# A change to a kernel

A Trainium2 kernel in raw Bass. Each change is traced through the code before it is run; then its result is given, and at the end why.

## The inputs

From the reference program:

~~~python
D_MODEL = 1024
BATCH = 1
SEQ = 256
DEPTH = 1
DEC_BATCH = 8
DEC_SEQ = 1
PAST_LEN = 1024
PAGE_SIZE = 128
HEAD_DIM = 64
A_HEADS = 8
A_WIDTH = A_HEADS * HEAD_DIM
A_DECAY_RANK = 64
A_ICLR_RANK = 64
A_GATE_RANK = 128
A_GN_EPS = 64e-5
B_HEADS = 8
B_KV_HEADS = 2
B_GROUP = B_HEADS // B_KV_HEADS
B_WIDTH = B_HEADS * HEAD_DIM
KV_WIDTH = B_KV_HEADS * HEAD_DIM
CMP_BLOCK = 32
CMP_HIDDEN = 128
SEL_BLOCK = 64
SEL_RATIO = SEL_BLOCK // CMP_BLOCK
TOP_N = 16
WINDOW = 512
Q_BLOCK = 128
FORCE_SCORE = 1e4
N_BUCKETS = 32
MAX_EXACT = N_BUCKETS // 2
MAX_DISTANCE = 1024
N_EXPERTS = 32
TOP_K = 4
D_FF = 1024
SWIGLU_ALPHA = 1.702
SWIGLU_LIMIT = 7.0
MOE_CHUNK = 128
NORM_EPS = 1e-6
NEG_INF = -1e30
A_COLS = (A_WIDTH, A_WIDTH, A_WIDTH, A_DECAY_RANK, A_ICLR_RANK, A_GATE_RANK)
A_PROJ = 3 * A_WIDTH + A_DECAY_RANK + A_ICLR_RANK + A_GATE_RANK
B_PROJ = B_WIDTH + 6 * KV_WIDTH + 3 * B_HEADS
GATE_PROJ = 2 * D_MODEL
MIX_COLS = (A_PROJ, B_PROJ, GATE_PROJ)
~~~

The reference program's inputs, by name, type and shape:

~~~text
x_prompt: float32 [1, 256, 1024]
x_sample: float32 [8, 1, 1024]
cache_cmp_kv: float32 [1, 80, 128, 2, 2, 64]
cache_sel_kv: float32 [1, 80, 128, 2, 2, 64]
state_win_kv: float32 [1, 8, 512, 2, 2, 64]
state_rwkv: float32 [1, 8, 8, 64, 64]
state_rwkv_shift: float32 [1, 8, 1792]
page_table: int32 [8, 8]
norm_attn: float32 [1, 1024]
w_in: float32 [1, 1024, 5144]
mu_shift: float32 [1, 1792]
w0: float32 [1, 512]
w_decay_up: float32 [1, 64, 512]
a0: float32 [1, 512]
w_iclr_up: float32 [1, 64, 512]
w_gate_up: float32 [1, 128, 512]
k_k: float32 [1, 512]
k_a: float32 [1, 512]
r_k: float32 [1, 8, 64]
ln_x_w: float32 [1, 512]
ln_x_b: float32 [1, 512]
pe_cmp_k: float32 [1, 32, 64]
pe_cmp_v: float32 [1, 32, 64]
w_cmp_k1: float32 [1, 2048, 128]
w_cmp_k2: float32 [1, 128, 64]
w_cmp_v1: float32 [1, 2048, 128]
w_cmp_v2: float32 [1, 128, 64]
rel_bias: float32 [32, 8]
w_br_a: float32 [1, 512, 1024]
w_br_b: float32 [1, 512, 1024]
w_out: float32 [1, 1024, 1024]
norm_ffn: float32 [1, 1024]
w_router: float32 [1, 1024, 32]
b_router: float32 [1, 32]
w_up: float32 [1, 32, 1024, 2048]
b_up: float32 [1, 32, 2048]
w_down: float32 [1, 32, 1024, 1024]
b_down: float32 [1, 32, 1024]
norm_final: float32 [1024]
~~~

## The kernel

This version passes the check below. Parts that the changes do not touch are left out, as marked.

~~~python
import math
from contextlib import ExitStack
import numpy as np
import concourse.bass as bass
from concourse import mybir
F32 = mybir.dt.float32
BF16 = mybir.dt.bfloat16
I32 = mybir.dt.int32
U32 = mybir.dt.uint32
ALU = mybir.AluOpType
ACT = mybir.ActivationFunctionType
AX = mybir.AxisListType.X
P = 128
# ... lines 14 to 23 left out
CH = 64
# ... lines 25 to 29 left out
NEXP, TOPK, FF = 32, 4, 1024
# ... lines 31 to 34 left out
MORE = 16
NCHUNK = NEXP + MORE
# ... lines 37 to 43 left out
def shape_constants():
# ... lines 45 to 51 left out
    masks = np.concatenate([np.eye(P), same / HD, same] + [np.tile(m, (2, 1)) for m in small], 1).astype(f)
# ... lines 53 to 56 left out
    bucket = np.where(dist < 16, dist, np.minimum(16 + (ratio * f(16)).astype(np.int32), 31))
# ... lines 58 to 74 left out
    tok = (P * np.arange(3)[None, :, None] + i[:, None, None]) + np.zeros((1, 1, TOPK), int)
    dest = np.stack([2 * tok + 1, 2 * (TOPK * tok + np.arange(TOPK)) + 1], -1).astype(f)
    pick = (np.arange(NEXP)[:, None] == np.arange(NEXP + 1)[None, :]).astype(f)
    return masks, carry, hot, cmp_seen, cols, samples, numbers, rank, dest, pick
def build(nc, a, o, scratch):
    ctx = ExitStack()
    with ctx:
# ... lines 82 to 91 left out
        def sb(stack, name, shape, dt=F32, side=None):
            return stack.enter_context(nc.sbuf_tensor(name, shape, dt, side=side))
        def at(name, shape, place, dt=F32):
            return nc.alloc_sbuf_tensor_at(name, shape, dt, offset=place)
# ... lines 96 to 106 left out
        psum = ctx.enter_context(nc.psum_tensor("bank", [P, 8, 512], F32))
        banks = [psum[:, i, :] for i in range(8)]
        masks = sb(ctx, "masks", [P, 3 * P + 11 * CH])
        ident, mean_m, ones_m = (masks[:, P * j:P * j + P] for j in range(3))
        id_m, low_m, up_m, upi_m, level0T_m, *level_m = (masks[:, 3 * P + CH * j:3 * P + CH * j + CH] for j in range(11))
        prm = sb(ctx, "prm", [P, NPRM])
        gain = sb(ctx, "ffn_gain", [P, D])
        R = {}
        after = P
        for name, cols_ in (("wr", KD * NEXP), ("num", 2 * P + 1), ("rk", 2 * P), ("br", NEXP), ("dest", 3 * TOPK * 2)):
            R[name] = masks[:, after:after + cols_]
            after += cols_
        R["wr"], R["rk"] = R["wr"].rearrange("p (c n) -> p c n", n=NEXP), R["rk"].rearrange("p (c n) -> p c n", n=P)
        R["dest"] = R["dest"].rearrange("p (t k j) -> p t k j", t=3, k=TOPK)
        R["in"] = sem("route_consts_in", True)
        R["gcol"] = sb(ctx, "gain_columns", [P, 4, 2])
        x = sb(ctx, "x", [P, 3, D])
        top_w = sb(ctx, "top_w", [P, 3, TOPK])
        src_row = sb(ctx, "src_row", [P, NCHUNK], U32)
        slot_tw = sb(ctx, "slot_tokens", [P, NCHUNK, 2])
# ... lines 127 to 129 left out
        PAIR = 4 * 4 * FF
        BASE = nc.sbuf_base
        LINE = 512
        DEAD = -(-(BASE + 4 * (NT - MT + 12) * T + 4 * 4 * HD) // LINE) * LINE
        SPARE = DEAD + 3 * PAIR
        SEL = SPARE + 21 * LINE
        TEMPS = SEL + 5 * PAIR
        pairs = [at(f"ring{i}", [P, 2, 2 * FF], z) for i, z in enumerate(
            [DEAD, DEAD + PAIR, DEAD + 2 * PAIR, SEL + 4 * PAIR] + [SEL + PAIR * i for i in range(4)])]
        ninth = at("ring_ninth", [P, 2, 2 * FF], TEMPS)
        ring_in = {2 * i: sem(f"ring_in{i}", True) for i in range(8)}
        def slot_of(k):
            return pairs[k // 2][:, k % 2, :]
        def upper_weights(sp, e, parts):
            for q in parts:
                sp.dma_start(pairs[q][:], a["w_up"][0][e, 256 * q:256 * q + 256, :].rearrange("(p c) n -> p c n", c=2)).then_inc(ring_in[2 * q], 16)
        def lower_weights(sp, e):
            for j in range(2):
                slot = 8 + 4 * e + 2 * j
                sp.dma_start(pairs[slot // 2][:], a["w_down"][0][e, 512 * j:512 * j + 512, :].rearrange("(p b c) n -> p b (c n)", b=2, c=2)).then_inc(ring_in[slot], 16)
        bias_rows, bias_picks = at("ex_bias", [2 * NEXP, 3 * FF], BASE + 16384), at("ex_pick", [2 * NEXP, NEXP + 1], BASE + 28672)
# ... lines 151 to 171 left out
        def cmp_piece(pool, p):
            src = a["cache_cmp_kv"][0].rearrange("n (q s r) a g d -> (n q s) (r a g d)", q=4, s=8)
            for t in range(2):
                pool.indirect_dma_start(C["raw"][p][:, t, :], None, src,
                                        bass.IndirectOffsetOnAxis(ap=C["idx"][:, p, t:t + 1], axis=0)).then_inc(C["raw_in"][p], 16)
        def cmp_weights(sp, dst, late, done, paced=False):
            for i, name in enumerate("kv"):
                for g, gs in enumerate(halves_of):
                    if paced and i + g:
# ... lines 181 to 189 stand in the diff
        def rwkv():
            C["w1"], C["w2"] = sb(front, "w_cmp1", [P, 2, 16, P]), sb(front, "w_cmp2", [P, 2, HD])
            C["idx"] = sb(front, "block_rows", [P, 8, 2], U32)
            C["gate_w"] = C["w1"][:].rearrange("p a b c -> p (a b c)").rearrange("p (r k n) -> p r k n", r=2, k=KD)
            C["gate_in"] = [sem(f"gate_w_in{i}", True) for i in range(2)]
            C["hT"] = sb(front, "hT", [P, KD, T])
            xf = x[:].rearrange("p a b -> p (a b)")
            late = gT[:].rearrange("p a b -> p (a b)")
            C["raw"] = [z.rearrange("p (t c) -> p t c", t=2) for z in (xf[:, 0:2048], late[:, 0:2048])]
# ... lines 199 to 202 left out
            C["sS"] = late[:, 2048:4096].rearrange("p (i j) -> p i j", j=HD)
# ... lines 204 to 218 left out
        def project(ps, ar, q, wc, av, br, vt, ktt, r, k, v):
            with nc.Block() as block, ExitStack() as st:
# ... lines 221 to 246 left out
                prmT, pv, hTp, hT_ok = sem("prm_turned"), sem("prev_turned"), sem("h_turned"), sem("h_ready")
# ... lines 248 to 261 left out
                def _(sp):
# ... lines 263 to 265 left out
                    sp.dma_start(masks[:], a["c_masks"]).then_inc(const_in, 16)
# ... lines 267 to 376 left out
                def _(dve):
# ... lines 378 to 401 left out
                    tt_(hT[:, :, TP:T], banks[7][:, NA_T * TS:(NA_T + KD) * TS].rearrange("p (k t) -> p k t", t=TS),
                        prm[:, PRM["norm_attn"]:PRM["norm_attn"] + KD].unsqueeze(2).to_broadcast([P, KD, TS]), ALU.mult).then_inc(hs_ok, 1)
# ... lines 404 to 459 left out
                    for p in range(8):
                        ts_(C["idx"][:, p, :], pages[:], 32.0, cols8[:, p:p + 1], ALU.mult, ALU.add).then_inc(C["idx_ok"], 1)
# ... lines 462 to 470 left out
                def _(pe):
# ... lines 472 to 475 left out
                    nc.tensor.transpose(banks[6][:, 0:NPRM], rows[:, :], ident[0:NPRM, 0:NPRM]).then_inc(prmT, 1)
# ... lines 477 to 566 left out
        def rwkv_chunks(ar, q, bk, wc, av, br, vt, ktt, r, v):
            with nc.Block() as block, ExitStack() as st:
# ... lines 569 to 706 left out
                def _(pe):
# ... lines 708 to 775 left out
                    def added(lo, lh, rh, start, ok):
# ... lines 777 to 1323 left out
        def attend_samples(sel, qg, yb, B1, sc_, sel_in, br_in):
            with nc.Block() as block, ExitStack() as st:
# ... lines 1326 to 1351 left out
                sexp, ptd, pte_a, pte_d, pv, y_ok, yt, ybt, ybe = (
                    sem("s_" + n) for n in ("exp", "p_turned", "pT_act", "pT_dve", "pv", "y_ready", "y_turned", "yb_turned", "yb_ready"))
# ... lines 1354 to 1396 left out
                def _(dve):
# ... lines 1398 to 1407 left out
                    for u in range(0, 20, 2):
# ... lines 1409 to 1416 left out
                        if u == 8:
# ... lines 1418 to 1420 left out
                            nc.vector.tensor_copy(sc4[:], sc[:][:, None, :].to_broadcast([P, 4, 32])).then_inc(cp_ok, 1)
# ... lines 1422 to 1468 left out
                def _(pe):
# ... lines 1470 to 1517 left out
                    for gi in range(6):
# ... lines 1519 to 1523 left out
                        if gi == 3:
                            pe.wait_ge(cp_ok, 1)
                            mmul(banks[3][:, 128:160], group, sc[:], start=True, stop=True)
                            nc.tensor.transpose(banks[3][:, 2 * P:3 * P], sc4[:].rearrange("p a b -> p (a b)"), ident).then_inc(impd, 1)
# ... lines 1528 to 1531 left out
                    for i in range(8):
                        mm = nc.tensor.transpose(banks[4 + i // 4][:, P * (i % 4):P * (i % 4) + P], ss[:, P * i:P * i + P], ident)
# ... lines 1534 to 1539 left out
                    for i in range(4):
                        mm = nc.tensor.transpose(banks[6][:, P * i:P * i + P], sw[:, P * i:P * i + P], ident)
# ... lines 1542 to 1556 left out
                    for g, gs in enumerate(halves_of):
                        mm = mmul(banks[3 + g][gs, 0:P], y[:], ident, start=True, stop=True)
                    mm.then_inc(yt, 1)
        def merge(sel, br_in):
            with nc.Block() as block, ExitStack() as st:
                mix = at("mixed", [P, KD, T], SPARE)
# ... lines 1563 to 1565 left out
                xT, part, fold, wr = M["xT"], M["part"], M["fold"], R["wr"]
# ... lines 1567 to 1571 left out
                root_w = at("table_of_root", [P, 1], TEMPS)
# ... lines 1573 to 1576 left out
                def _(sp):
# ... lines 1578 to 1583 left out
                    for dst, src in ((gain[:], bass.AP(a["norm_final"].tensor, 0, [[0, P], [1, D]])),
                                     (R["gcol"][:], a["norm_ffn"][0].rearrange("(q p c) -> p q c", q=4, c=2)),
                                     (R["br"], bass.AP(a["b_router"].tensor, 0, [[0, P], [1, NEXP]])),
                                     (R["wr"], a["w_router"][0].rearrange("(c p) n -> p c n", p=P)),
                                     (R["num"], a["c_numbers"]), (R["rk"], a["c_rank"]), (R["dest"], a["c_dest"])):
                        sp.dma_start(dst, src).then_inc(R["in"], 16)
# ... lines 1590 to 1598 left out
                def _(pool):
# ... lines 1600 to 1602 left out
                    pool.wait_ge(R["in"], 16 * 7)
# ... lines 1604 to 1606 left out
                def _(act):
                    nc.scalar.activation(root_w[:], ident[:, 0:1], ACT.Sqrt)
# ... lines 1609 to 1614 left out
                def _(dve):
                    step = stepper(dve, dve_chain)
                    tt_, stt = nc.vector.tensor_tensor, nc.vector.scalar_tensor_tensor
                    nc.vector.tensor_scalar(twice, ident, 2.0, None, ALU.mult).then_inc(twice_ok, 1)
                    nc.vector.memset(fold[:, NEXP:2 * NEXP], 1.0 / (NEXP * D))
                    for g in range(4):
                        gs = slice(NEXP * g, NEXP * g + NEXP)
                        nc.vector.tensor_copy(fold[gs, 0:NEXP], ident[gs, gs])
# ... lines 1623 to 1628 left out
                    dve.wait_ge(R["in"], 16 * 7)
                    tt_(wr[:], wr[:], prm[:, PRM["norm_ffn"]:PRM["norm_ffn"] + KD].unsqueeze(2).to_broadcast([P, KD, NEXP]), ALU.mult).then_inc(wr_ok, 1)
# ... lines 1631 to 1636 left out
                def _(pe):
# ... lines 1638 to 1668 left out
                    for m in range(KD):
                        gs = slice(NEXP * (m % 4), NEXP * (m % 4) + NEXP)
                        pe.wait_ge(sqd, m + 1)
                        mm = mmul(banks[3][gs, 0:T], R["rk"][:, 1, 0:NEXP], sqT[:, m, :], start=(m < 4), stop=(m >= 4))
                    mm.then_inc(partd, 1)
                    filled(banks[7], 1)
        B, S = {}, {}
        def expert_buffers():
            front.close()
            sb(moe, "ex_all", [P, (TEMPS - BASE) // 4])
            work = at("ex_work", [P, 8, 512], BASE)
            B["bias"], B["pick"] = bias_rows, bias_picks
            for name, shape, dt, place in (("pick_up", [2 * NEXP, SLOTS], F32, BASE + 28832), ("pick_down", [2 * NEXP, SLOTS], F32, BASE + 29088),
                                           ("si", [P, 1], U32, BASE + 29344), ("tw", [P, 2], F32, BASE + 29376),
                                           ("iota", [P, 3 * P], F32, SPARE), ("back", [P, 3 * P], F32, SPARE + 1536)):
                B[name] = at("ex_" + name, shape, place, dt)
            for i, name in enumerate(("h", "g", "lin", "sig", "y", "xg")):
                B[name] = work[:, i]
            for i, name in enumerate(("xT", "hT")):
                B[name] = work[:, 6 + i].rearrange("p (a b) -> p a b", a=4)
# ... lines 1689 to 1695 stand in the diff
            row_banks = [banks[i] for i in (0, 1, 2, 3, 7, 0)]
            xT, lparts, fold = M["xT"], M["part"], M["fold"]
            wr, br, num, rk, dest = (R[z] for z in ("wr", "br", "num", "rk", "dest"))
            ss, top_d = sb(st, "ffn_ss", [P, 3]), sb(st, "top_below", [P, 3, TOPK])
            lg = sb(st, "logits", [P, 3, NEXP])
            top, topi, topf = sb(st, "top8", [P, 3, 8]), sb(st, "top8_i", [P, 3, 8], U32), sb(st, "top8_f", [P, 3, 8])
# ... lines 1702 to 1705 left out
            tmp = sb(st, "route_tmp", [P, NEXP])
            part, slot, ocol, first = (sb(st, "rt_" + n, [P, 3, TOPK]) for n in ("part", "slot", "ocol", "first"))
            cell = at("cells", [P, 3, TOPK, 2, NEXP], SPARE + 3072)
            more_cell = at("more_cells", [P, 3, TOPK, 2, MORE], SPARE + 3072)
            ohr, xeq = at("one_hot_times", [P, 3, TOPK, NEXP], SPARE + 6144), at("extra_hit", [P, 3, TOPK, MORE], SPARE + 7680)
            own = at("first_rows", [P, 3, SLOTS], SPARE + 7680)
# ... lines 1712 to 1717 stand in the diff
            wl, upto = sb(st, "over_w", [1, MORE, NEXP]), sb(st, "over_upto", [1, NEXP])
            warm = sb(st, "table_of_exp", [P, 1])
            ss_ok, more_chain = Signal("ss_cleared"), Signal("rt_more_step")
            ms, root, h_ok, td, te, lgd, rkd = (sem("rt_" + n) for n in (
                "ms", "root", "h_ready", "turned", "x_ready", "logits", "ranks"))
            more_ok, more_tab, more_rows = (sem("rt_more_" + n) for n in ("cells", "table", "rows"))
            own_ok, first_d, first_ok = (sem("rt_first_" + n) for n in ("pick", "summed", "rows"))
            rst_ok, msd, asg_ok, mxr, ex, cell_ok, tab = (sem("rt_" + n) for n in (
                "rms_ready", "mean_squares", "assigned_ready", "below_ready", "exp", "cells_ready", "table"))
            def sp_routes(sp):
                sp.wait_ge(S["routes_done"], 1)
                sp.dma_start(ninth[:], a["w_up"][0][1, 0:256, :].rearrange("(p c) n -> p c n", c=2)).then_inc(S["ninth_in"], 16)
            def act_routes(act):
                act.wait_ge(ms, 2)
                nc.scalar.activation(ss[:], ss[:], ACT.Sqrt).then_inc(root, 1)
                nc.scalar.activation(warm[:], ident[:, 0:1], ACT.Exp)
                def rows_out(i):
# ... lines 1735 to 1740 left out
                    if i % 2:
                        t0 = TILES[t][0]
                        act.wait_ge(h_ok, i + 1)
                        act.dma_start(scratch["h"][t0:t0 + n, :], h[0:n, t, :]).then_inc(S["rows_stored"], 16)
# ... lines 1745 to 1752 left out
            def dve_routes(dve):
# ... lines 1754 to 1771 left out
                tt_(top_d[:], top[:, :, 0:TOPK], top[:, :, 0:1].to_broadcast([P, 3, TOPK]), ALU.subtract).then_inc(mxr, 1)
                step(nc.vector.tensor_copy(topf[:], topi[:]))
                step(tt_(oh[:], num[:, 0:NEXP].unsqueeze(1).unsqueeze(1).to_broadcast([P, 3, TOPK, NEXP]), topf[:, :, 0:TOPK].unsqueeze(3).to_broadcast([P, 3, TOPK, NEXP]), ALU.is_equal))
                red(asg[:], oh[:].rearrange("p t k e -> p t e k"), axis=AX).then_inc(asg_ok, 1)
                step(tt_(cell[:, :, :, 0, 0:NEXP], oh[:], dest[:, :, :, 0].unsqueeze(3).to_broadcast([P, 3, TOPK, NEXP]), ALU.mult))
# ... lines 1777 to 1779 left out
                step(tt_(top_w[:], top_w[:], tsum[:].unsqueeze(2).to_broadcast([P, 3, TOPK]), ALU.mult))
                step(tt_(cell[:, :, :, 1, 0:NEXP], oh[:], top_w[:].unsqueeze(3).to_broadcast([P, 3, TOPK, NEXP]), ALU.mult))
                dve.wait_ge(rkd, 1)
                step(nc.vector.tensor_copy(rank[:, 0:2, :].rearrange("p a b -> p (a b)"), banks[5][:, 0:64]))
                step(nc.vector.tensor_copy(rank[0:TS, 2, :], banks[5][0:TS, 64:96]))
                for t in range(3):
                    ts_(own[:, t, :], num[:, P:P + SLOTS], rank[:, t, 0:1], asg[:, t, 0:1], ALU.is_equal, ALU.mult).then_inc(own_ok, 1)
                step(tt_(ohr[:], oh[:], rank[:].unsqueeze(2).to_broadcast([P, 3, TOPK, NEXP]), ALU.mult))
# ... lines 1788 to 1795 stand in the diff
                step(nc.vector.tensor_copy(cnt[:], banks[5][:, 96:128]))
                step(ts_(extra[:], cnt[:], float(SLOTS), None, ALU.is_gt))
                for full in range(2, 5):
                    step(stt(extra[:], cnt[:], float(SLOTS * full), extra[:], ALU.is_gt, ALU.add))
# ... lines 1800 to 1807 stand in the diff
                step(nc.vector.tensor_copy(upto[:], base[0:1, :]))
                step(tt_(base[:], base[:], extra[:], ALU.subtract))
                for t in range(3):
                    step(ts_(B["iota"][:, P * t:P * t + P], num[:, 0:P], 2.0, float(2 * P * t + 1), ALU.mult, ALU.add))
                step(tt_(wl[:], upto[:].unsqueeze(1).to_broadcast([1, MORE, NEXP]),
                         num[0:1, 0:MORE].unsqueeze(2).to_broadcast([1, MORE, NEXP]), ALU.is_le))
                step(red(ov[:, MORE:2 * MORE], wl[:], axis=AX))
# ... lines 1815 to 1820 stand in the diff
                    ins = nc.vector.tensor_tensor(B["xT"][:, :, gs], bank.rearrange("p (k s) -> p k s", k=4)[:, :, gs],
                                                  R["gcol"][:, 2 * g:2 * g + 2].rearrange("p q c -> p (q c)").unsqueeze(2).to_broadcast([P, 4, SLOTS]), ALU.mult)
                ins.then_inc(S["xT_ready"], 1)
            def table_rows(step, bank, first_col, n, signal):
                b7 = bank[:, 0:2 * n].rearrange("p (a b) -> p a b", a=2)
                cols = slice(first_col, first_col + n)
                step(nc.vector.tensor_scalar(empty[:, cols], b7[:, 0, :], 0.0, 1e6, ALU.is_equal, ALU.mult))
                step(nc.vector.scalar_tensor_tensor(rows_f[:, cols], b7[:, 0, :], num[:, 2 * P:2 * P + 1], empty[:, cols], ALU.add, ALU.add))
                step(nc.vector.tensor_copy(slot_tw[:, cols, :].rearrange("p c j -> p j c"), b7))
                nc.vector.tensor_copy(src_row[:, cols], rows_f[:, cols]).then_inc(signal, 1)
            def dve_routes_more(dve):
# ... lines 1832 to 1834 left out
                step(tt_(ohr[:], oh[:], base[:].unsqueeze(1).unsqueeze(1).to_broadcast([P, 3, TOPK, NEXP]), ALU.mult))
                step(red(ocol[:], ohr[:], axis=AX))
                step(ts_(part[:], rki[:], float(SLOTS), None, ALU.is_ge))
                step(ts_(first[:], rki[:], float(SLOTS), None, ALU.is_lt))
                for full in range(2, 5):
                    step(stt(part[:], rki[:], float(SLOTS * full), part[:], ALU.is_ge, ALU.add))
                step(stt(slot[:], part[:], -float(SLOTS), rki[:], ALU.mult, ALU.add))
                step(stt(ocol[:], part[:], -1.0, ocol[:], ALU.add, ALU.add))
                step(stt(ocol[:], first[:], -100.0, ocol[:], ALU.mult, ALU.add))
                last = lambda ap, n: ap.unsqueeze(3).to_broadcast([P, 3, TOPK, n])
                step(tt_(xeq[:], num[:, 0:MORE].unsqueeze(1).unsqueeze(1).to_broadcast([P, 3, TOPK, MORE]), last(ocol[:], MORE), ALU.is_equal))
                for j in range(2):
                    step(tt_(more_cell[:, :, :, j, :], xeq[:], last(top_w[:] if j else dest[:, :, :, 0], MORE), ALU.mult))
                for t in range(3):
                    tt_(hit[:, t], num[:, P:2 * P].unsqueeze(1).to_broadcast([P, TOPK, P]), slot[:, t].unsqueeze(2).to_broadcast([P, TOPK, P]),
                        ALU.is_equal).then_inc(more_ok, 1)
                dve.wait_ge(more_tab, 1)
                table_rows(step, banks[7], NEXP, MORE, more_rows)
                dve.wait_ge(more_rows, 1)
            def pool_routes(pool):
                pool.wait_ge(S["rows_stored"], 48)
# ... lines 1856 to 1858 left out
            def pe_routes_more(pe):
                for i in range(12):
                    if i % TOPK == 0:
                        pe.wait_ge(more_ok, i // TOPK + 1)
                    n = TILES[i // TOPK][1]
                    mm = nc.tensor.matmul(banks[7][:, 0:2 * MORE], hit[0:n, i // TOPK, i % TOPK, :], more_cell[0:n, i // TOPK, i % TOPK].rearrange("p a b -> p (a b)"),
                                          start=(i == 0), stop=(i == 11))
                mm.then_inc(more_tab, 1)
            def pe_routes(pe):
                mmul = nc.tensor.matmul
                for lo, signal in ((1, msd), (0, lgd)):
                    for t, (t0, n) in enumerate(TILES):
                        mm = mmul(banks[4 + lo][0:n, NEXP * t:NEXP * t + NEXP], lparts[:, lo, t0:t0 + n],
                                  fold[:, NEXP * lo:NEXP * lo + NEXP], start=True, stop=True)
                    mm.then_inc(signal, 1)
                filled(banks[6], 2)
                for i in range(6):
                    t0, n = TILES[i // 2]
                    if i == 5:
                        pe.wait_ge(h_ok, 1)
                    for j in range(4):
                        mm = nc.tensor.transpose(row_banks[i][0:n, P * j:P * j + P], xT[:, 4 * (i % 2) + j, t0:t0 + n], ident)
                    mm.then_inc(td, 1)
                pe.wait_ge(asg_ok, 1)
                for t, (t0, n) in enumerate(TILES):
                    for u in range(t + 1):
                        nu = TILES[u][1]
                        mmul(banks[5][0:n, 32 * t:32 * t + 32], rk[0:nu, 0 if u == t else 1, 0:n], asg[0:nu, u, :], start=(u == 0), stop=(u == t))
# ... lines 1887 to 1893 stand in the diff
                    for g in range(2):
# ... lines 1895 to 1904 stand in the diff
                pe.wait_ge(first_ok, 1)
# ... lines 1906 to 1913 stand in the diff
                expert_tiles(B, S, st, *route(st))
            moe.close()
        def halves(table):
            return table.rearrange("t (c d) -> (t c) d", c=2)
        def expert_tiles(B, S, st, sp_routes, pool_routes, act_routes, dve_routes, pe_routes, gains, dve_routes_more, pool_routes_more, pe_routes_more):
            early_banks = ((2, 7), (2, 4), (0, 2), (0, 3), (1, 5), (1, 6))
            late_banks = ((2, 4), (2, 2), (0, 3), (0, 5), (1, 0), (1, 1))
# ... lines 1921 to 1923 left out
            names = ("w", "x_in", "x_turned", "xT", "up", "g", "lin", "sig", "l", "h", "h_turned", "hT", "down", "y_ready", "comb", "idx", "pick", "tw", "back", "added")
            w_in, x_in, x_turned, xT_ready, up_done, g_ready, lin_ready, sig_ready, l_ok, h_ready, h_turned, hT_ready, \
                down_done, y_ready, comb_ok, idx, pick_ok, tw_read, back_ok, added = (sem("more_" + n) for n in names)
# ... lines 1927 to 1930 left out
            sq, ms, root, y_ok = (sem("fin_" + n) for n in ("squares", "ms", "root", "y_ready"))
# ... lines 1932 to 1934 left out
            def each(eng, tile, count=None, routes_more=None):
                with eng.If((more_of(eng) if count is None else count) > 0):
                    if routes_more is not None:
# ... lines 1938 to 1941 left out
            with nc.Block() as block:
                @block.sync
                def _(sp):
                    sp_routes(sp)
                    def up(e, wait, parts=range(4), first_free=False):
                        for q in parts:
                            if first_free and q == 0:
                                sp.wait_ge(S["up_used"], 1)
                            elif wait and q < 3:
                                sp.wait_ge(S["up_used"], 3 * (e - 1) + q + 1)
                            elif wait:
                                sp.wait_ge(S["up_done"], e)
                            sp.dma_start(pairs[q][:],
                                         a["w_up"][0][bass.ds(e, 1), 256 * q:256 * q + 256, :].rearrange("e (p c) n -> (e p) c n", c=2)
                                         ).then_inc(ring_in[2 * q], 16)
                    def down(e, half, wait):
                        for j in range(2):
                            slot = 8 + 4 * half + 2 * j
                            if wait and j < 1:
                                sp.wait_ge(S["down_used"], 1 * (e - 2) + j + 1)
                            elif wait:
                                sp.wait_ge(S["down_done"], e - 1)
                            sp.dma_start(pairs[slot // 2][:],
                                         a["w_down"][0][bass.ds(e, 1), 512 * j:512 * j + 512, :].rearrange("e (p b c) n -> (e p) b (c n)", b=2, c=2)
                                         ).then_inc(ring_in[slot], 16)
                    up(1, True, (1, 2, 3))
                    up(2, True, first_free=True)
                    down(2, 0, True)
                    up(3, True)
                    down(3, 1, True)
                    with sp.Fori(2, NEXP // 2) as pair:
                        for half in range(2):
                            up(2 * pair + half, True)
                            down(2 * pair + half, half, True)
                    def further(c, e, first):
                        if not first:
                            sp.wait_ge(down_done, c)
# ... lines 1979 to 1982 left out
                    sp.wait_ge(S["down_done"], NEXP)
# ... lines 1984 to 1992 left out
                def _(pool):
                    step = stepper(pool, pool_chain)
                    last_row = pool.to_reg(2 * T - 1)
                    def gather(e, n, wait):
                        if wait:
                            pool.wait_ge(S["x_in"], 16 * (e - 1))
                        nc.gpsimd.tensor_copy(B["si"][:], src_row[:, bass.ds(e, 1)]).then_inc(S["idx"], 1)
                        pool.wait_ge(S["idx"], n)
                        if wait:
# ... lines 2002 to 2007 left out
                    pool.wait_ge(S["table_read"], 1)
# ... lines 2009 to 2011 left out
                    def further(c, e, first):
                        nc.gpsimd.tensor_copy(B["si"][:], src_row[:, bass.ds(c + NEXP, 1)]).then_inc(idx, 1)
                        pool.wait_ge(idx, c + 1)
# ... lines 2015 to 2023 left out
                def _(act):
                    act_routes(act)
                    def turned_h(e):
                        act.wait_ge(S["h_turned"], e + 1)
                        nc.scalar.activation(B["hT"][:].rearrange("p a b -> p (a b)"), banks[7][:], ACT.Copy).then_inc(S["hT_ready"], 1)
# ... lines 2029 to 2031 left out
                    def rows(e, wait):
                        act.wait_ge(S["down_done"], e + 1)
                        if wait:
                            act.wait_ge(S["comb"], 3 * e)
                        nc.scalar.activation(B["y"][:], banks[4][:], ACT.Copy).then_inc(S["y_ready"], 1)
# ... lines 2037 to 2053 left out
                    copy = lambda dst, bank: nc.scalar.activation(dst, bank[:], ACT.Copy)
                    def further(c, e, first):
                        act.wait_ge(g_ready, c + 1)
                        nc.scalar.activation(B["sig"][:], B["g"][:], ACT.Sigmoid, scale=1.702).then_inc(sig_ready, 1)
                        act.wait_ge(h_turned, c + 1)
                        copy(B["hT"][:].rearrange("p a b -> p (a b)"), banks[7]).then_inc(hT_ready, 1)
                        act.wait_ge(down_done, c + 1)
                        copy(y[:], banks[4]).then_inc(y_ready, 1)
                    each(act, further)
                    nc.scalar.activation(root_in[:], ident[:, 0:1], ACT.Sqrt)
# ... lines 2064 to 2077 left out
                def _(dve):
# ... lines 2079 to 2083 left out
                    def back(e):
                        nc.vector.tensor_copy(B["tw"][:], slot_tw[:, bass.ds(e, 1), :].rearrange("p c j -> p (c j)")).then_inc(S["tw_read"], 1)
                        dve.wait_ge(S["tw_read"], e + 1)
                        nc.vector.tensor_scalar(B["back"][:], B["iota"][:], B["tw"][:, 0:1], B["tw"][:, 1:2], ALU.is_equal, ALU.mult).then_inc(S["back_ready"], 1)
                    def adds(e, wait, to):
                        if wait:
                            dve.wait_ge(S["added"], 6 * e)
                        for i, (t, bank) in enumerate(to):
                            n = TILES[t][1]
                            dve.wait_ge(S["comb"], 3 * e + i // 2 + 1)
                            dst = x[0:n, t, 512 * (i % 2):512 * (i % 2) + 512]
                            nc.vector.tensor_tensor(dst, banks[bank][0:n, :], dst, ALU.add).then_inc(S["added"], 1)
                    def pick_upper(e):
                        nc.vector.tensor_copy(B["pick_up"][:], B["pick"][:, bass.ds(e, 1)].to_broadcast([2 * NEXP, SLOTS])).then_inc(S["pick_up"], 1)
                    def pick_lower(e):
                        dve.wait_ge(S["down_done"], e)
                        nc.vector.tensor_copy(B["pick_down"][:], B["pick"][:, bass.ds(e, 1)].to_broadcast([2 * NEXP, SLOTS])).then_inc(S["pick_down"], 1)
                    def tile(e):
                        dve.wait_ge(S["up_done"], e + 1)
                        nc.vector.tensor_scalar(g[:], banks[0][:], 7.0, None, ALU.min).then_inc(S["g_ready"], 1)
                        nc.vector.tensor_scalar(lin[:], banks[1][:], 7.0, -7.0, ALU.min, ALU.max).then_inc(S["u_read"], 1)
                        dve.wait_ge(S["g_ready"], e + 1)
                        dve.wait_ge(S["u_read"], e + 1)
# ... lines 2107 to 2111 left out
                    back(0)
                    dve.wait_ge(S["rows_stored"], 48)
# ... lines 2114 to 2119 left out
                    back(1)
# ... lines 2121 to 2123 left out
                    with dve.Fori(3, LATE) as e:
                        adds(e - 2, True, early_banks)
                        back(e - 1)
# ... lines 2127 to 2130 left out
                    back(LATE - 1)
                    with dve.Fori(LATE, NEXP - 1) as e:
# ... lines 2133 to 2136 left out
                        back(e)
# ... lines 2138 to 2140 left out
                    back(NEXP - 1)
                    more_tiles = more_of(dve)
                    adds(NEXP - 1, True, late_banks)
                    dve.wait_ge(S["added"], 6 * NEXP)
                    def further(c, e, first):
                        if not first:
                            dve.wait_ge(down_done, c)
                        nc.vector.tensor_copy(B["pick_up"][:], B["pick"][:, bass.ds(e, 1)].to_broadcast([2 * NEXP, SLOTS])).then_inc(pick_ok, 1)
                        dve.wait_ge(x_turned, c + 1)
                        for k in range(2):
                            ks = slice(SLOTS * k, SLOTS * k + SLOTS)
                            mul = nc.vector.tensor_tensor(B["xT"][:, :, ks], banks[6].rearrange("p (k s) -> p k s", k=4)[:, :, ks],
                                                          prm[:, PRM["norm_ffn"] + 4 * k:PRM["norm_ffn"] + 4 * k + 4].unsqueeze(2).to_broadcast([P, 4, SLOTS]), ALU.mult)
# ... lines 2154 to 2163 left out
                        nc.vector.tensor_copy(B["tw"][:], slot_tw[:, bass.ds(c + NEXP, 1), :].rearrange("p c j -> p (c j)")).then_inc(tw_read, 1)
                        dve.wait_ge(tw_read, c + 1)
                        nc.vector.tensor_scalar(B["back"][:], B["iota"][:], B["tw"][:, 0:1], B["tw"][:, 1:2], ALU.is_equal, ALU.mult).then_inc(back_ok, 1)
                        dve.wait_ge(comb_ok, c + 1)
                        for i, (t, bank) in enumerate(sums):
                            n = TILES[t][1]
                            dst = x[0:n, t, 512 * (i % 2):512 * (i % 2) + 512]
                            nc.vector.tensor_tensor(dst, banks[bank][0:n, :], dst, ALU.add).then_inc(added, 1)
                        dve.wait_ge(added, 6 * (c + 1))
# ... lines 2173 to 2195 left out
                def _(pe):
                    mmul = nc.tensor.matmul
                    def turn_x(e, back=False):
                        pe.wait_ge(S["x_in"], 16 * e)
                        if back:
                            pe.wait_ge(S["added"], 6 * (e - 2))
                        for k in range(4):
                            mm = nc.tensor.transpose(banks[6][:, P * k:P * k + P], B["xg"][:, 256 * (k // 2):256 * (k // 2) + 256].rearrange("s (p c) -> s c p", c=2)[:, k % 2, :], ident)
                        mm.then_inc(S["x_turned"], 1)
                    def turn_h(e):
                        pe.wait_ge(S["h_ready"], e + 1)
                        for k in range(4):
                            mm = nc.tensor.transpose(banks[7][:, P * k:P * k + P], B["h"][:].rearrange("s (p c) -> s c p", c=4)[:, k, :], ident)
                        mm.then_inc(S["h_turned"], 1)
                    def comb(e, wait, to, read=None):
                        pe.wait_ge(S["y_ready"], e + 1)
                        pe.wait_ge(S["back_ready"], e + 1)
                        if wait:
                            pe.wait_ge(S["added"], 6 * e)
                        for i, (t, bank) in enumerate(to):
                            if bank == 0:
                                pe.wait_ge(S["u_read"], read)
                            hs = slice(SLOTS * (i % 2), SLOTS * (i % 2) + SLOTS)
# ... lines 2219 to 2225 stand in the diff
                            pe.wait_ge(S["u_read"], e)
                        pe.wait_ge(S["pick_up"], e + 1)
                        for n in (0, 2, 1, 3):
                            lo, es = SLOTS * (n % 2), slice(NEXP * (n // 2), NEXP * (n // 2) + NEXP)
                            mmul(banks[n // 2][lo:lo + SLOTS, :], B["pick_up"][es, :], B["bias"][es, 512 * n:512 * n + 512], start=True, stop=False)
                        pe.wait_ge(S["xT_ready"], e + 1)
                        for k in range(KD):
                            if back and k == 2:
                                comb(e - 2, back > 1, early_banks)
                            if back and k == 4:
                                pe.wait_ge(S["added"], 6 * (e - 2) + 1)
                            if wait and not late and k == 4:
                                turn_h(e - 1)
                            if first_pair is not None and k == 0:
                                pe.wait_ge(first_pair, 16)
                            elif k == 0:
                                pe.wait_ge(ring_in[k], 16 * e)
                            elif k % 2 == 0:
                                pe.wait_ge(ring_in[k], 16 * (e + 1))
                            for n in range(4):
                                lo = SLOTS * (n % 2)
                                mm = mmul(banks[n // 2][lo:lo + SLOTS, :], B["xT"][:, k % 4, SLOTS * (k // 4):SLOTS * (k // 4) + SLOTS],
# ... lines 2248 to 2253 stand in the diff
                        if wait:
                            pe.wait_ge(S["y_ready"], e)
                        if late:
                            pe.wait_ge(S["added"], 6 * (e - 1) + 1)
                        pe.wait_ge(S["pick_down"], e + 1)
                        for n in range(2):
                            mmul(banks[4][SLOTS * n:SLOTS * n + SLOTS, :], B["pick_down"][0:NEXP, :], B["bias"][0:NEXP, 2 * FF + 512 * n:2 * FF + 512 * n + 512],
                                 start=True, stop=False)
                        for j in range(2):
                            pe.wait_ge(ring_in[8 + 4 * half + 2 * j], 16 * (pair + 1))
                            for c in range(4):
                                k = 4 * j + c
                                for n in range(2):
                                    mm = mmul(banks[4][SLOTS * n:SLOTS * n + SLOTS, :], B["hT"][:, k % 4, SLOTS * (k // 4):SLOTS * (k // 4) + SLOTS],
                                              slot_of(8 + 4 * half + 2 * j + c // 2)[:, D * (c % 2) + 512 * n:D * (c % 2) + 512 * n + 512], start=False, stop=(k == KD - 1))
# ... lines 2269 to 2276 stand in the diff
                    down(0, 0, 0, False)
                    up(2, True, 1)
                    turn_x(3, True)
                    down(1, 0, 1, True)
                    up(3, True, 2)
                    turn_x(4, True)
                    down(2, 1, 0, True)
                    with pe.Fori(2, LATE // 2) as pair:
                        up(2 * pair, True, 2)
                        turn_x(2 * pair + 1, True)
                        down(2 * pair - 1, pair - 1, 1, True)
                        up(2 * pair + 1, True, 2)
                        turn_x(2 * pair + 2, True)
                        down(2 * pair, pair, 0, True)
                    comb(LATE - 2, True, late_banks, LATE)
                    turn_h(LATE - 1)
                    down(LATE - 1, LATE // 2 - 1, 1, True, True)
                    def expert(e, pair, half, more):
                        up(e, True, 0, True)
                        comb(e - 1, True, late_banks, e + 1)
# ... lines 2297 to 2305 left out
                    comb(NEXP - 1, True, late_banks, NEXP)
                    def further(c, e, first):
                        if not first:
                            pe.wait_ge(added, 6 * c)
                        pe.wait_ge(x_in, 16 * (c + 1))
                        for k in range(4):
                            mm = nc.tensor.transpose(banks[6][:, P * k:P * k + P], B["xg"][:, P * k:P * k + P], ident)
# ... lines 2313 to 2316 left out
                        for n in range(4):
# ... lines 2318 to 2321 left out
                            mm = mmul(banks[n // 2][lo:lo + SLOTS, :], B["pick_up"][0:NEXP, :], B["bias"][0:NEXP, 512 * n:512 * n + 512], start=False, stop=True)
                        mm.then_inc(up_done, 1)
                        pe.wait_ge(h_ready, c + 1)
                        for k in range(4):
                            mm = nc.tensor.transpose(banks[7][:, P * k:P * k + P], B["h"][:, P * k:P * k + P], ident)
                        mm.then_inc(h_turned, 1)
                        pe.wait_ge(hT_ready, c + 1)
                        for n in range(2):
# ... lines 2330 to 2333 left out
                            mm = mmul(banks[4][lo:lo + SLOTS, :], B["pick_up"][0:NEXP, :], B["bias"][0:NEXP, 2 * FF + 512 * n:2 * FF + 512 * n + 512], start=False, stop=True)
                        mm.then_inc(down_done, 1)
                        pe.wait_ge(y_ready, c + 1)
                        pe.wait_ge(back_ok, c + 1)
                        for i, (t, bank) in enumerate(sums):
                            hs = slice(SLOTS * (i % 2), SLOTS * (i % 2) + SLOTS)
                            mm = mmul(banks[bank], B["back"][hs, P * t:P * t + P], y[hs, :], start=True, stop=True)
                        mm.then_inc(comb_ok, 1)
                    pe.wait_ge(S["added"], 6 * NEXP)
# ... lines 2343 to 2377 left out
~~~

## The check

Each version is built for the chip and then run in the instruction-level simulator with its race detector on. The run must end, and the outputs must be finite and agree with the reference within bounds. A version can fail by a data race, a semaphore race, a deadlock, NaN or inf, wrong values, a read of memory that it has not written, or a refusal by the build. The simulator fills memory that was never written with NaN and refuses most reads of bytes that still belong to an earlier tile.

## Change 1, to the kernel above

~~~diff
--- before.py
+++ after.py
@@ -181,9 +181,9 @@
                         sp.wait_ge(done, 16 * (2 * i + g))
                     sp.dma_start(dst[gs, i], a[f"w_cmp_{name}1"][0][1024 * late:1024 * late + 1024, :].rearrange("(r d) n -> d r n", d=HD)).then_inc(done, 16)
         halves_of = (slice(0, HD), slice(HD, P))
-        def filled(bank, n):
+        def filled(bank, n, dense=masks[:, 0:2 * P]):
             for _ in range(n):
-                nc.tensor.matmul(bank[:, 0:2 * P], ident, masks[:, 0:2 * P], start=True, stop=True)
+                nc.tensor.matmul(bank[:, 0:2 * P], ident, dense, start=True, stop=True)
         def gate_weights(sp, g):
             c0 = 3096 + 256 * g
             sp.dma_start(C["gate_w"][:, g % 2], a["w_in"][0][:, c0:c0 + 256].rearrange("(k p) n -> p k n", p=P)).then_inc(C["gate_in"][g % 2], 16)
@@ -1689,7 +1689,7 @@
             B["x0"] = work[:, 7]
             B["rows"] = work[:, 0:6].rearrange("p (a b) c -> p a (b c)", a=3)
             for n in ("up_used", "down_used", "x_in", "x_turned", "xT_ready", "up_done", "g_ready", "sig_ready", "h_ready",
-                      "h_turned", "hT_ready", "down_done", "y_ready", "tw_read", "back_ready", "comb", "added", "u_read", "idx", "pick_up", "pick_down", "rows_stored", "table_read", "routes_done", "ninth_in"):
+                      "h_turned", "hT_ready", "down_done", "y_ready", "tw_read", "back_ready", "comb", "added", "u_read", "idx", "pick_up", "pick_down", "rows_stored", "table_read", "routes_done", "ninth_in", "table"):
                 S[n] = sem("ex_" + n)
         def route(st):
             h = B["rows"]
@@ -1712,6 +1712,9 @@
             oh = at("one_hot", [P, 3, TOPK, NEXP], SPARE + 8448)
             rki, base = at("rt_rank_k", [P, 3, TOPK], SPARE + 9984), at("extra_base", [P, NEXP], SPARE + 10048)
             hit = xT[:].rearrange("p a b -> p (a b)")[:, 0:3 * TOPK * P].rearrange("p (a b c) -> p a b c", a=3, b=TOPK)
+            late_hits = {1: ((0, 2, masks[:, P:P + 2 * P].rearrange("p (k c) -> p k c", c=P)), (2, 4, R["rk"])),
+                         2: ((0, 3, at("hit_of_samples", [P, 3, P], SPARE + 6144)[:]), (3, 4, at("hit_of_samples_last", [P, 1, P], SPARE + 10176)[:]))}
+            hits = {0: ((0, 4, hit[:, 0]),), **late_hits}
             rows_f = sb(st, "rows_f", [P, NCHUNK])
             empty = sb(st, "rows_empty", [P, NCHUNK])
             ov = sb(st, "over_f", [1, 2 * MORE])
@@ -1788,8 +1791,9 @@
                 step(red(rki[:], ohr[:], axis=AX))
                 dve.wait_ge(td, 6)
                 for t in range(3):
-                    tt_(hit[:, t], num[:, P:2 * P].unsqueeze(1).to_broadcast([P, TOPK, P]), rki[:, t].unsqueeze(2).to_broadcast([P, TOPK, P]),
-                        ALU.is_equal).then_inc(cell_ok, 1)
+                    for k0, k1, where in hits[t]:
+                        tt_(where, num[:, P:2 * P].unsqueeze(1).to_broadcast([P, k1 - k0, P]), rki[:, t, k0:k1].unsqueeze(2).to_broadcast([P, k1 - k0, P]),
+                            ALU.is_equal).then_inc(cell_ok, 1)
                 dve.wait_ge(bias_in, 96)
                 nc.vector.tensor_copy(B["pick_up"][:], B["pick"][:, 0:1].to_broadcast([2 * NEXP, SLOTS])).then_inc(S["pick_up"], 1)
                 nc.vector.tensor_copy(B["pick_down"][:], B["pick"][:, 0:1].to_broadcast([2 * NEXP, SLOTS])).then_inc(S["pick_down"], 1)
@@ -1800,8 +1804,6 @@
                 step(nc.vector.memset(tmp[:], 1.0))
                 dve.wait_ge(S["x_turned"], 1)
                 gains(banks[4])
-                dve.wait_ge(tab, 1)
-                table_rows(step, banks[7], 0, NEXP, S["table_read"])
                 step(nc.vector.tensor_tensor_scan(base[:], tmp[:], extra[:], 0.0, ALU.mult, ALU.add))
                 step(nc.vector.memset(ov[:], 0.0))
                 step(nc.vector.tensor_copy(ov[:, 0:1], base[0:1, NEXP - 1:NEXP]))
@@ -1815,6 +1817,8 @@
                 step(ts_(ov[:, MORE:2 * MORE], ov[:, MORE:2 * MORE], float(NEXP - 1), None, ALU.min))
                 nc.vector.tensor_copy(over[:], ov[:]).then_inc(S["routes_done"], 1)
                 dve.wait_ge(S["routes_done"], 1)
+                dve.wait_ge(S["table"], 1)
+                table_rows(step, banks[7], 0, NEXP, S["table_read"])
             def gains(bank):
                 for g in range(2):
                     gs = slice(SLOTS * g, SLOTS * g + SLOTS)
@@ -1887,7 +1891,7 @@
                 for u, (_, nu) in enumerate(TILES):
                     mm = mmul(banks[5][:, 96:128], rk[0:nu, 1, :], asg[0:nu, u, :], start=(u == 0), stop=(u == 2))
                 mm.then_inc(rkd, 1)
-                filled(banks[6], 2)
+                filled(banks[6], 2, num[:, 0:2 * P])
                 for t, (_, n) in enumerate(TILES):
                     pe.wait_ge(own_ok, t + 1)
                     pe.wait_ge(h_ok, 2 * t + 2)
@@ -1895,10 +1899,11 @@
                         mm = mmul(banks[4][SLOTS * g:SLOTS * g + SLOTS, :], own[0:n, t, :], h[0:n, t, 512 * g:512 * g + 512], start=(t == 0), stop=(t == 2))
                 mm.then_inc(first_d, 1)
                 def table(t):
-                    pe.wait_ge(cell_ok, t + 1)
+                    pe.wait_ge(cell_ok, 2 * t + 1)
                     n = TILES[t][1]
                     for k in range(TOPK):
-                        mm = mmul(banks[7][:, 0:2 * NEXP], hit[0:n, t, k, :], cell[0:n, t, k].rearrange("p a b -> p (a b)"),
+                        k0, _, where = [z for z in hits[t] if z[0] <= k < z[1]][0]
+                        mm = mmul(banks[7][:, 0:2 * NEXP], where[0:n, k - k0, :], cell[0:n, t, k].rearrange("p a b -> p (a b)"),
                                   start=(t == 0 and k == 0), stop=(t == 2 and k == 3))
                     return mm
                 table(0)
@@ -1906,8 +1911,7 @@
                 for k in range(4):
                     mm = nc.tensor.transpose(banks[4][:, P * k:P * k + P], B["x0"][:, 256 * (k // 2):256 * (k // 2) + 256].rearrange("s (p c) -> s c p", c=2)[:, k % 2, :], ident)
                 mm.then_inc(S["x_turned"], 1)
-                table(1)
-                table(2).then_inc(tab, 1)
+                return table
             return sp_routes, pool_routes, act_routes, dve_routes, pe_routes, gains, dve_routes_more, pool_routes_more, pe_routes_more
         def experts():
             with ExitStack() as st:
@@ -2219,7 +2223,7 @@
                             mm = mmul(banks[bank], B["back"][hs, P * t:P * t + P], B["y"][hs, :], start=True, stop=True)
                             if i % 2:
                                 mm.then_inc(S["comb"], 1)
-                    def up(e, wait, back, late=False, first_pair=None, e_ninth=False):
+                    def up(e, wait, back, late=False, first_pair=None, e_ninth=False, table=None):
                         if late:
                             pe.wait_ge(S["added"], 6 * (e - 1))
                         elif wait:
@@ -2248,6 +2252,9 @@
                                           (ninth[:, k, :] if e_ninth and k < 2 else slot_of(k))[:, 512 * n:512 * n + 512], start=False, stop=(k == KD - 1))
                             if k % 2 and k < KD - 1:
                                 mm.then_inc(S["up_used"], 1)
+                            if table is not None and k == 1:
+                                table(1)
+                                table(2).then_inc(S["table"], 1)
                         mm.then_inc(S["up_done"], 1)
                     def down(e, pair, half, wait, late=False):
                         pe.wait_ge(S["hT_ready"], e + 1)
@@ -2269,8 +2276,8 @@
                             if j < 1:
                                 mm.then_inc(S["down_used"], 1)
                         mm.then_inc(S["down_done"], 1)
-                    pe_routes(pe)
-                    up(0, False, 0, False, ring_in[0])
+                    table = pe_routes(pe)
+                    up(0, False, 0, False, ring_in[0], False, table)
                     turn_x(1)
                     up(1, True, 0, False, S["ninth_in"], True)
                     turn_x(2)
~~~

### Trace

1. The diff, hunk by hunk.
 - `filled` gains `dense`, defaulting to `masks[:, 0:2 * P]`.
 - `S` gains a semaphore `"table"`.
 - `late_hits`/`hits` place the hit matrices: t=0 in `hit[:, 0]` (inside `xT`); t=1 in `masks[:, P:3P]` and `R["rk"]`; t=2 at SPARE+6144 and SPARE+10176.
 - The DVE loop writes `where`, once per piece.
 - `table_rows(..., 0, NEXP, ...)` moves from after `gains` to after `S["routes_done"]`, and waits on `S["table"]` instead of `tab`.
 - The second `filled(banks[6], 2)` reads `num`.
 - `table(t)` waits `2 * t + 1`; `table(1)` and `table(2)` move into `up(0)` after k=1. `pe_routes` returns `table`.

2. Counts of `cell_ok`. Pieces per t are 1, 2, 2, so the value is 1 after t=0, 3 after t=1 and 5 after t=2. The waits are 1, 3, 5. For t=1, k=3 the piece is `(2, 4, R["rk"])` at index 1; for t=2, k=3 it is `(3, 4, ...)` at index 0. All indices are legal.

3. Is `masks[:, P:3P]` still needed? `after = P`, and `R["wr"]` takes 8*32 = 256 columns, so those columns hold `wr`. `num` starts at 3P (257 columns) and `rk` follows at 5P+1. The first `filled(banks[6], 2)` reads half of `wr`, but it is issued ahead of the six transposes. DVE waits `td` 6, and the Trainium skill's TensorE page says matmuls start and complete in program order. The second call reads `num[:, 0:2P]`, columns 3P to 5P, filled under `R["in"]` and clear of both new writes. Closed.

4. Is `rk` overwritten while the rank matmuls read it? Their last one is the count matmul with `rkd`, and `dve.wait_ge(rkd, 1)` stands before the hit loop. Closed by that wait.

5. SPARE bytes. `cell` runs 3072–6144, `ohr` 6144–7680, `own` 7680–8448, `oh` 8448–9984, `rki` 9984–10032, `base` 10048–10176. The t=2 pieces take 6144–7680 and 10176–10688, under 21*512 = 10752. `ohr` was last read by the `red` into `rki`, wrapped in `step`. In the further path `ohr` is rewritten long after the table. No clash here.

6. Bank 7 as an open group. `table(0)` starts it with `start=True`; then come transposes into bank 4, bias and weight matmuls into banks 0 and 1, and `table(1)`, `table(2)` back in bank 7. Nothing between writes bank 7. `turn_h(0)` writes it only after `h_ready`, which DVE signals after `table_rows` has read it. The group is sound.

7. Deadlock? `up(0)` needs `pick_up`, `xT_ready` and `ring_in`; DVE gives the first two before it waits `S["table"]`. `turn_x(1)` needs `x_in`, which needs `table_read`; that follows `S["table"]`, which PE gives earlier in its own queue. No cycle. The moved scan and `ov` steps read `cnt`-derived data, not the table.

8. What did the removed `tab` wait protect? DVE formerly finished the whole table before `nc.vector.tensor_copy(over[:], ov[:]).then_inc(S["routes_done"], 1)`. SP does `sp.wait_ge(S["routes_done"], 1)` and then DMAs 16384 bytes per partition into `ninth`, placed at TEMPS. Now `routes_done` fires with the table matmuls and `table_rows` still outstanding.
 Hit matrices: t=0 is in `xT`, read by `table(0)` before the transposes that signal `x_turned`, and DVE waits `x_turned` before `gains`. The t=1 and t=2 hits are outside TEMPS. Those reads are covered.

9. What does `table_rows` itself write? It writes `empty[:, cols]`, `rows_f[:, cols]`, `slot_tw` and `src_row`. The last two are `sb(ctx, ...)`, below BASE. `rows_f` and `empty` are `sb(st, ...)`. Where do they lie? `expert_buffers` allocates `ex_all` with `(TEMPS - BASE) // 4` words, so the default-side stack then ends at TEMPS, and the `st` tensors of `route` follow: `ss`, `top_d`, `lg`, `top`, and on to `rows_f` and `empty`. Sizes ahead of `rows_f` that are printed: 12 + 48 + 384 + 3*96 + 128 + 4*48 bytes, about 1 KiB; lines 1702 to 1705 add some small route tensors. That puts `rows_f` (192 bytes) and `empty` (192 bytes) a few KiB past TEMPS, inside the 16 KiB of `ninth`.

10. Does the rest of the code agree with that placement? Of the tensors that `route` allocates, those whose values must outlive `routes_done` for `dve_routes_more` sit at explicit SPARE places: `oh`, `rki`, `base`. The `st` tensors used there (`part`, `slot`, `ocol`, `first`, `rows_f`, `empty`) are all written afresh there, much later, after `ninth` was consumed in `up(1)`. This is the pattern of `st` space handed to `ninth` at `routes_done`. The exact allocator base is not printed, so some doubt stays.

11. Is there an ordering between the `ninth` DMA and the late `table_rows`? SP waits only `routes_done`; DVE waits `routes_done` and `S["table"]`. `S["table"]` comes from PE after k=1 of expert 0, which waits `ring_in[0]`, not `ninth_in`; `ninth_in` is waited on only in `up(1)`, later. So the DMA write and DVE's writes and reads of `rows_f` and `empty` are unordered. The same overlap could also spoil row indices or expert 1 weights.

12. Weighing. Counts, banks, masks reuse and SPARE space hold. The exposed place is `rows_f`/`empty` against `ninth` after the early `routes_done`: two writers with nothing between them. The forecast is a data race, with the remaining doubt resting on where the default allocation puts the `st` tensors.

Verdict before the run: it fails with a data race (chance of passing: 30 in 100).

### Result

The version failed with a data race.

~~~text
RaceCondition: Single-core race (core 0)
WRITE(rows_empty) without proper synchronization with prior op WRITE(ring_ninth_57) that updates ex_ninth_in to 16, but this WRITE only waited on ex_ninth_in >= 0 since its last clear or decrement (140 increments before that are not counted). The prior op is SDMA packets on HWDGE queue of SP (qSPDynamicHW) engines 0,1,2,3,4,5,6,7,8,9,10,11,12,13,14,15 (#127 on engine 0).
Prior Instruction I-4921 :  SP DMACopy wait:S[ex_routes_done]>=1 out=[dt.float32@ring_ninth_57_set:[[4096, 128], [1, 4096]]] in=[dt.float32@in_w_up_set+2097152:[[4096, 128], [1, 4096]]] queue=qSPDynamicHW mode=Copy oob_is_err=True cce_op=AluOpType.bypass single_packet=False ant_dge_precooked=True  update:S[ex_ninth_in]+=16
Current Instruction I-5639 : DVE TensorScalarPtr wait:S[ex_table]>=1 out=[dt.float32@rows_empty_set:[[48, 128], [1, 32]]] in=[dt.float32@bank_set+3584:[[4096, 128], [1, 32]], 0, 1000000] op0=AluOpType.is_equal reverse0=False op1=AluOpType.mult reverse1=False apply_transpose=False is_tensor_scalar_addr=False is_scalar_tensor_tensor=False is_tensor_tensor_scan=False negate_second_output=False  update:S[dve_step]++1
~~~

## Trying a fix

Steps 9 and 11 found this: DVE's WRITE(rows_empty) follows SP's WRITE(ring_ninth_57) with ex_ninth_in awaited only at 0. rows_f shares the slip. Both need bytes outside ninth; own's 768 at SPARE + 7680 are free once S["table"] arrives, and the early routes_done stays.

~~~diff
--- before.py
+++ after.py
@@ -1716,6 +1716,6 @@
                          2: ((0, 3, at("hit_of_samples", [P, 3, P], SPARE + 6144)[:]), (3, 4, at("hit_of_samples_last", [P, 1, P], SPARE + 10176)[:]))}
             hits = {0: ((0, 4, hit[:, 0]),), **late_hits}
-            rows_f = sb(st, "rows_f", [P, NCHUNK])
-            empty = sb(st, "rows_empty", [P, NCHUNK])
+            rows_f = at("rows_f", [P, NCHUNK], SPARE + 7680)
+            empty = at("rows_empty", [P, NCHUNK], SPARE + 7872)
             ov = sb(st, "over_f", [1, 2 * MORE])
             wl, upto = sb(st, "over_w", [1, MORE, NEXP]), sb(st, "over_upto", [1, NEXP])
~~~

The two tensors fill SPARE + 7680 to 8064, inside own and below oh at 8448. PE reads own before the matmul that signals S["table"], so those reads are finished. In the further path xeq is read before table_rows writes there again. The risk is that 384 bytes fewer on the st stack move unprinted tensors, or that a second race was hidden; both look small. Chance of passing: 85 in 100.

The patched version passed the check.

The run confirms that both temporaries can lie in the bytes of `own`; it passed in the simulator, and the patched version was not run on a chip. It cures the fault: `table_rows` no longer shares those bytes with `ninth`, and no wait was added. The early `routes_done` and the late table stay. Making SP wait for `S["table_read"]` before the DMA would also mend it, but would give up that overlap.

## Why change 1 failed

The rule, from the code: SP may fill `ninth` once `S["routes_done"]` is 1, so every use of `st` bytes under it must come earlier or wait until expert 1 has read the filled weights. Before the change, `table_rows` ran on DVE ahead of the `over` copy that raises `routes_done`.

A chip could be harmed too (not run). The Trainium skill's overview page calls unsynced concurrent access to the same memory a real hazard: weights could replace row indices, or `empty` and `rows_f` could overwrite expert 1's weights.

The trace in hindsight. The trace's forecast was right, and by the reported cause. Step 8 decided it by asking what the removed wait had protected; step 9 placed `rows_f` and `empty` past `TEMPS`, and step 11 showed that no semaphore joins the two writers.

Recounted: `cell_ok` reaches 1, 3, 5; the printed sizes in step 9 sum to 1052 bytes; the t=2 pieces end at 10688, under 10752; `num` starts at column 384 and `rk` at 641.

Step 9 guessed at the left-out lines 1702 to 1705, and step 10 kept a doubt about the allocator base; the message settles that `rows_empty` overlaps `ring_ninth`. The patched version keeps the moved hits and the late table, so those closures stood under the check.

To carry over. When a block is moved past an increment that lets another engine or a DMA reuse memory, list every temporary that block reads or writes, work out its address, and check it against the buffer handed over.
